# A change to a kernel

A Trainium2 kernel in Tile for eight cores. Each change is traced through the code before it is run; then its result is given, and at the end why.

## The inputs

From the reference program:

~~~python
D_MODEL = 1024
BATCH = 1
SEQ = 1024
DEPTH = 1
DN_HEAD_DIM = 128
DN_WIDTH = D_MODEL // 2
DN_HEADS = DN_WIDTH // DN_HEAD_DIM
SHORT_CONV = 4
GLA_VAL_DIM = 128
GLA_WIDTH = D_MODEL - DN_WIDTH
GLA_HEADS = GLA_WIDTH // GLA_VAL_DIM
GLA_KEY_DIM = GLA_VAL_DIM // 2
GLA_GATE_RANK = 16
GLA_TAU = 16.0
MIX_WIDTH = DN_WIDTH + GLA_WIDTH
IN_SPLITS = (DN_WIDTH, DN_WIDTH, DN_WIDTH, DN_WIDTH, DN_HEADS, DN_HEADS,
             GLA_HEADS * GLA_KEY_DIM, GLA_HEADS * GLA_KEY_DIM, GLA_WIDTH, GLA_WIDTH, GLA_GATE_RANK)
IN_WIDTH = sum(IN_SPLITS)
CHUNK = 64
D_FF = 2816
FFN_CONV = 3
ALPHA = (2.0 * DEPTH) ** 0.25
BETA_INIT = (8.0 * DEPTH) ** -0.25
EPS = 1e-6
kernel_name = "hybrid_deltanet_gla_convffn_deepnorm_adaln"
_first_inputs = setup_float32
_narrow_inputs = setup_float32
~~~

The reference program's inputs, by name, type and shape, before any split over the cores:

~~~text
x: bfloat16 [1, 1024, 1024]
c: bfloat16 [1, 1024]
ln0_g: bfloat16 [1024]
ln0_b: bfloat16 [1024]
w_ada: bfloat16 [1, 1024, 6144]
b_ada: bfloat16 [1, 6144]
w_in: bfloat16 [1, 1024, 3608]
dn_conv: bfloat16 [1, 4, 1536]
dn_a_log: bfloat16 [1, 4]
dn_dt_bias: bfloat16 [1, 4]
dn_norm_g: bfloat16 [1, 128]
gla_w_gate2: bfloat16 [1, 16, 256]
gla_b_gate: bfloat16 [1, 256]
gla_norm_g: bfloat16 [1, 128]
w_o: bfloat16 [1, 1024, 1024]
ln1_g: bfloat16 [1, 1024]
ln1_b: bfloat16 [1, 1024]
ffn_w_up: bfloat16 [1, 1024, 5632]
ffn_conv: bfloat16 [1, 3, 5632]
ffn_conv_b: bfloat16 [1, 5632]
ffn_w_down: bfloat16 [1, 2816, 1024]
ln2_g: bfloat16 [1, 1024]
ln2_b: bfloat16 [1, 1024]
~~~

## The kernel

This version passes the check below. Parts that the changes do not touch are left out, as marked.

~~~python
import numpy as np
import ml_dtypes
import concourse.bass as bass
from concourse import mybir
from concourse.libnrt import PhysicalAddress, get_dma_mask_from_physical, logical_to_physical_core_id
BF = mybir.dt.bfloat16
F32 = mybir.dt.float32
AF = mybir.ActivationFunctionType
ALU = mybir.AluOpType
AX = mybir.AxisListType
GROUPS = [list(range(8))]
ALPHA = 2.0 ** 0.25
EPS = 1e-6
NFF = 22
def input_shard_spec():
    r8 = ("core_a", "core_b", "hbm")
    hd = ("core_b", "hbm")
    return {
        "c": (None, r8),
        "w_ada": (None, r8, None),
        "dn_a_log": (None, hd),
        "gla_w_gate2": (None, None, hd),
        "gla_b_gate": (None, hd),
    }
LIMIT = 206 * 1024
LIFE = {
    "cf": (0, 1), "sumB": (4, 4), "xxx": (0, 0), "st": (0, 0), "mv": (0, 0), "hst": (0, 0), "lnv": (0, 0), "rs": (0, 0), "th": (0, 0), "sumA": (0, 0), "t8": (0, 0), "hTh": (0, 1), "rhs2": (0, 2), "brow": (0, 1), "yd": (0, 1), "spd": (0, 1), "junk2": (4, 4), "tb": (4, 4), "sso": (4, 4), "ft": (4, 4), "ftl": (4, 4), "st2": (7, 7), "y2": (7, 7),  "id0": (0, 9), "dum": (0, 0), "acs": (0, 0), "cb": (0, 7), "wupA": (0, 6), "wupB": (1, 6), "wdn": (5, 7), "wo": (4, 5),
    "r0T": (0, 5), "zg": (3, 4), "g2b": (0, 9), "b2b": (0, 9), "gtb": (0, 9),
    "wada": (0, 3), "xs": (0, 0), "xh": (0, 0), "xn": (0, 0), "xnh": (0, 0), "xr": (0, 4), "hT": (0, 3),
    "v1": (0, 0), "v2": (0, 0), "v3": (0, 4), "wqkv": (0, 1), "wgqk": (0, 3), "wzvg": (0, 3), "wgt": (0, 0),
    "ng": (0, 3), "diag": (0, 3), "gT": (0, 1), "ya": (0, 0), "sp": (0, 1), "laU": (0, 1), "dec": (0, 1),
    "dinc": (0, 3), "dstr": (0, 2), "E1": (0, 1), "E2": (0, 3), "E3": (0, 3), "E4": (0, 3), "pre": (0, 3),
    "KT": (1, 3), "QT": (1, 3), "K": (1, 3), "Q": (1, 3), "V": (1, 3), "vg": (0, 4), "sz": (0, 1),
    "qdm": (0, 3), "qd": (0, 4), "qg": (0, 4), "kdm": (0, 3), "gkT": (0, 3), "gkd": (0, 3), "gat": (0, 4),
    "Sx": (1, 4), "gS": (1, 3), "gSb": (1, 4), "sq": (1, 2), "sqT": (1, 2), "szv": (0, 3), "ez": (3, 3), "orow": (3, 4), "dfT": (3, 4), "gSin": (2, 4), "rxg": (2, 4), "kd": (1, 3), "vk": (1, 3), "deG": (1, 3),
    "N": (2, 2), "att": (2, 4), "SP": (3, 4), "rx": (3, 4), "Sin": (2, 4), "junk": (4, 4), "oz": (4, 4),
    "send": (4, 4), "recv": (2, 5), "oT": (4, 5), "dgt": (0, 0),
    "vv": (5, 5), "ony": (5, 5), "mean": (5, 5), "msq": (5, 5), "var": (5, 5), "rstd": (5, 5), "xc": (5, 5), "xt": (5, 6),
    "h1": (5, 6), "x1T": (5, 7), "act": (6, 7), "x1": (7, 7), "y2": (7, 7), "fin": (7, 8), "allo": (7, 8),
    "X4": (2, 3), "u": (3, 4), "nw": (3, 3), "AT": (3, 3), "QeT": (3, 4), "QPT": (3, 4),
}
def _consts():
# ... lines 43 to 46 left out
    one = np.ones((128, 128), np.float32)
# ... lines 48 to 50 left out
    ).astype(np.float32)
    ident = np.eye(128, dtype=np.float32)
    def bd(k):
        return ((r // k) == (c // k)).astype(np.float32)
    masks = [ident, up, (r < c).astype(np.float32), bd(8)]
    for k in (8, 16, 32, 64):
        masks.append(-(bd(2 * k) - bd(k)) * up)
    b16 = np.concatenate(masks, axis=1).astype(ml_dtypes.bfloat16)
    fl = np.zeros((8, 128, 2), np.float32)
    for p in range(8):
        fl[p, :, 0] = 1.0 if p >= 4 else 0.0
        fl[p, :, 1] = 1.0 if p > 0 else 0.0
    return f32, b16, fl
def _route(arm, src, dst):
    base = arm.logical - arm.logical % 8
    a, b = (logical_to_physical_core_id(base + r, arm.pa.node_id) for r in (src, dst))
    p = PhysicalAddress.from_phys(b)
    return p.pnc, arm.pa.rid, get_dma_mask_from_physical(a, b)
def kernel(tc, ins, outs):
    nc = tc.nc
# ... lines 71 to 74 left out
    fl_d = nc.inline_tensor(flnp, name="cflag")
    pid = nc.partition_id()
    s = pid // 4
    h = pid % 4
    x = ins["x"][0]
    w_in = ins["w_in"][0].rearrange("(k p) n -> p k n", p=128)
    with tc.sbuf_pool(name="pers", bufs=1) as P, tc.psum_pool(name="ps", bufs=4) as PP:
        placed = []
        def ps(dt=F32, tag="mm"):
            return PP.tile([128, 2048 // (4 if dt == F32 else 2)], dt, name=tag, tag=tag)
        def pf(dt=F32):
            return ps(dt, "fl")
        def sb(name, shape, dt=BF, life=None):
            b, d = life or LIFE.get(name, (0, 9))
            n = 1
            for v_ in shape[1:]:
                n *= v_
            n = -(-n * (4 if dt == F32 else 2) // 64) * 64
            off = 0
            for o_, sz_, b_, d_ in sorted(placed):
                if b <= d_ and b_ <= d and off + n > o_ and o_ + sz_ > off:
                    off = o_ + sz_
            assert off + n <= LIMIT, (name, off, n, sorted(placed))
            placed.append((off, n, b, d))
            return P.tile(shape, dt, name=name, offset=off)
        cf = sb("cf", [128, 768], F32)
        cb = sb("cb", [128, 8, 128])
        ident = sb("id0", [128, 128])[:]
        flag = sb("flag", [128, 2], F32)
        U, LG, ONE = cf[:, 0:128], cf[:, 128:256], cf[:, 256:384]
        UMU = cf[:, 384:640]
        LG16 = cf[:, 640:768]
        m_inc, m_str, m_bd8 = cb[:, 1, :], cb[:, 2, :], cb[:, 3, :]
        halfm = sb("halfm", [128, 8], F32)
        halfp = sb("halfp", [128, 4], F32)
        epst = sb("epst", [128, 1], F32)
        wupA = sb("wupA", [128, 4, 5632])
        wupB = sb("wupB", [128, 4, 5632])
        wdn = sb("wdn", [128, NFF, 1024])
        wo = sb("wo", [128, 8, 1024])
        r0T = sb("r0T", [128, 8, 160])
# ... lines 116 to 118 left out
        cv3 = sb("cv3", [128, 44], F32)
        modA = sb("modA", [128, 16], F32)
        modB = sb("modB", [128, 32], F32)
        def after(inst, others):
            inst = getattr(inst, "ins", inst)
            for o_ in others:
                tc.add_manual_dep(inst, getattr(o_, "ins", o_).name, mybir.DependencyInfo(mybir.DependencyClass.NoSync, mybir.DependencyReason.DATA), reason="table order")
        def table(name, others):
            after(nc.scalar.preload_act_table_set(name), others)
        exps, silus = [], []
# ... lines 129 to 137 left out
        v3 = sb("v3", [44, 128])
# ... lines 139 to 148 left out
        def rows(name):
            return ins[name].rearrange("o (j p) -> (o j) p", p=128) if len(ins[name].shape) == 2 else ins[name].rearrange("(j p) -> j p", p=128)
# ... lines 151 to 155 left out
        dum = sb("dum", [128, 512])
# ... lines 157 to 177 left out
        def warm(n, src=None):
            pt = pf()
            for _ in range(n):
                nc.tensor.matmul(pt[:], dum[:, 0:128], dum[:] if src is None else src, start=True, stop=True)
        warm(8)
        b_adaT = cv1[:, 0:48]
        g0, b0 = cv1[:, 48:56], cv1[:, 56:64]
        g1, b1 = cv1[:, 64:72], cv1[:, 72:80]
        fcb = cv1[:, 80:124]
        with tc.manual_schedule(engines={mybir.EngineType.PE, mybir.EngineType.DVE, mybir.EngineType.Activation}):
# ... lines 188 to 195 left out
            st = sb("st", [128, 3, 2, 6], F32)
            mv = sb("mv", [128, 4, 2], F32)
            hst = sb("hst", [5, 6], F32)
            acs = sb("acs", [128, 1024])
            rs = sb("rs", [128, 4], F32)
            lnv = sb("lnv", [128, 4], F32)
            def act_stats(src, n, mean, ssq, sm):
                nc.scalar.activation(acs[0:n, :], src, AF.Identity, accum_out=sm)
                nc.scalar.activation(mean, sm, AF.Copy, scale=-1.0 / 1024)
                nc.scalar.activation(acs[0:n, :], src, AF.Square, bias=mean, accum_out=ssq)
# ... lines 206 to 209 left out
            def ada(j0, j1, name, gate, gate2=None):
# ... lines 211 to 219 left out
                with tc.collective(replica_groups=GROUPS, shared_outs=[every[:]], sems=1) as cc:
                    cc.remote_dma_broadcast_einops(every[:], mine[:], remote_sem=cc.sems[0], repeat="R p f -> S p R f")
                    if gate is not None:
                        nc.gpsimd.tensor_copy(gate, mine[:, 0:1])
                    cc.wait_inc(cc.sems[0], 16, acquire=[every[:]])
                return every
            for c in range(2):
# ... lines 227 to 270 left out
            def trn(c):
                for k in range(8):
                    nc.tensor.transpose(ptk[k // 2][:, (k % 2) * 512 + c * 128:(k % 2) * 512 + (c + 1) * 128], xn[:, c, k * 128:(k + 1) * 128], ident)
# ... lines 274 to 287 left out
            sumA = sb("sumA", [128, 16], F32)
# ... lines 289 to 292 left out
            t8 = sb("t8", [128, 8], F32)
# ... lines 294 to 301 left out
            hTh = sb("hTh", [128, 8, 4])
            def bc8(ap, n):
                return ap.unsqueeze(2).to_broadcast((128, 8, n))
            for k in range(8):
# ... lines 306 to 309 left out
            xhT = sb("xhT", [128, 8, 5], F32)
            nc.vector.tensor_copy(xhT[:], pth3[:, :, 0:5])
            th = sb("th", [128, 8, 3], F32)
            nc.vector.tensor_tensor(th[:], xhT[:, :, 0:3], bc8(S1[:], 3), op=ALU.mult)
            nc.vector.tensor_tensor(hTh[:, :, 0:3], th[:], bc8(B1[:], 3), op=ALU.add)
        def f4(t):
            return t.rearrange("p c f -> p (c f)")
        def bc4(m, n=128):
            return m.unsqueeze(1).to_broadcast((m.shape[0], 4, n))
# ... lines 319 to 321 left out
        brow = sb("brow", [1, 72], F32)
# ... lines 323 to 334 left out
        xr = sb("xr", [128, 1024])
        nc.gpsimd.tensor_copy(xr[:], xn[:, bass.ds(h, 1), :].rearrange("p o f -> p (o f)"))
        pre = sb("pre", [128, 3, 516])
        def proj(i):
            pt = pf()
            for k in range(8):
                nc.tensor.matmul(pt[:], wqkv[:, i, k, :], hT[:, k, :], start=k == 0, stop=k == 7)
            if i:
                nc.vector.tensor_copy(pre[:, i, 4:516], pt[:])
            else:
                nc.scalar.copy(pre[:, i, 4:516], pt[:])
        vg = sb("vg", [128, 4, 128])
        sz = sb("szv", [128, 4, 256])
        def zvg(c):
            pt = pf()
            for k in range(8):
                nc.tensor.matmul(pt[:, 0:384], hT[:, k, c * 128:(c + 1) * 128], wzvg[:, k, :], start=k == 0, stop=k == 7)
            nc.vector.tensor_copy(vg[:, c, :], pt[:, 256:384])
            silus.append(nc.scalar.activation(sz[:, c, :], pt[:, 0:256], AF.Silu))
        KT = sb("KT", [128, 512])
        QT = sb("QT", [128, 512])
        K = sb("K", [128, 4, 128])
        Q = sb("Q", [128, 4, 128])
        V = sb("V", [128, 4, 128])
        def convT(i, dT):
            pt = pf()
            for j in range(4):
                nc.tensor.matmul(pt[:], diag[:, 3 * j + i, :], pre[:, i, 1 + j:513 + j], start=j == 0, stop=j == 3)
            silus.append(nc.scalar.activation(dT[:], pt[:], AF.Silu))
        def convR(i, dR):
            pt = pf()
            for c in range(4):
                for j in range(4):
                    nc.tensor.matmul(pt[:, c * 128:(c + 1) * 128], pre[:, i, 1 + j + 128 * c:129 + j + 128 * c], diag[:, 3 * j + i, :], start=j == 0, stop=j == 3)
            silus.append(nc.scalar.activation(f4(dR[:]), pt[:], AF.Silu))
# ... lines 370 to 376 left out
        with tc.manual_schedule(engines={mybir.EngineType.PE}):
# ... lines 378 to 386 left out
            yd = sb("yd", [128, 32], F32)
            spd = sb("spd", [128, 4, 8], F32)
# ... lines 389 to 462 left out
            N = sb("N", [128, 4, 128])
# ... lines 464 to 471 left out
        def nt(name):
            return sb(name, [128, 4, 128], life=LIFE.get(name, (2, 2)))
        ib = bc4(ident)
        ib2 = ident.unsqueeze(1).to_broadcast((128, 2, 128))
        T = {n: nt(n) for n in ("Nd", "NdT", "INdT", "N2", "A2", "N2T", "A4", "WT", "X0", "XT0", "Z0", "X1", "XT1", "X4")}
# ... lines 477 to 486 left out
        rqs = sb("rqs", [128, 4], F32)
# ... lines 488 to 494 left out
        def mm(g, lhs, rhs, eye=False):
            pt = ps()
            for i in range(2):
                c = 2 * g + i
                o_ = pt[:, i * 128:(i + 1) * 128]
                if eye:
                    nc.tensor.matmul(o_, ident, ident, start=True, stop=False)
                nc.tensor.matmul(o_, lhs[:, c, :], rhs[:, c, :], start=not eye, stop=True)
            return pt[:, 0:256].rearrange("p (c f) -> p c f", f=128)
        def inv(g):
            sl = slice(2 * g, 2 * g + 2)
            A, D = nc.scalar.copy, nc.vector.tensor_copy
            E, F = (A, D) if g == 0 else (D, A)
# ... lines 508 to 574 left out
        def run(gens):
            while gens:
                for g in list(gens):
                    try:
                        next(g)
                    except StopIteration:
                        gens.remove(g)
# ... lines 582 to 585 left out
        convR(0, Q)
        evB = ada(16, 48, "B", wupA[:, 0, 0:1])
        wup_d = ins["ffn_w_up"][0].rearrange("(k p) n -> p k n", p=128)
        wdn_d = ins["ffn_w_down"][0].rearrange("(k p) n -> p k n", p=128)
        for k in range(4):
            q1.dma_start(out=wupA[:, k, :], in_=wup_d[:, k, :])
        for c in range(4):
            zvg(c)
        table("natural_log_exp_and_others", silus)
        run([filler()])
        for c in range(4):
            if c:
                nc.gpsimd.tensor_tensor(Pg[:, c:c + 1], Pg[:, c - 1:c], E3[:, c - 1, 127:128], op=ALU.mult)
            else:
                nc.gpsimd.memset(Pg[:, 0:1], 1.0)
        nc.gpsimd.tensor_tensor(br[:], beta[:], rk, op=ALU.mult)
        nc.gpsimd.tensor_tensor(rkl[:], rk, eG[:, 4:8], op=ALU.mult)
        nc.gpsimd.tensor_scalar(nbr[:], br[:], -1.0, None, op0=ALU.mult)
        nc.gpsimd.tensor_scalar(rqs[:], rq, 128.0 ** -0.5, None, op0=ALU.mult)
        for c in range(4):
            nc.gpsimd.tensor_scalar(vk[:, c, 128:256], K[:, c, :], eG[:, c:c + 1], None, op0=ALU.mult)
            nc.gpsimd.tensor_scalar(vk[:, c, 0:128], V[:, c, :], ri[:, c:c + 1], None, op0=ALU.mult)
            nc.gpsimd.tensor_scalar(kd[:, c, :], K[:, c, :], rkl[:, c:c + 1], None, op0=ALU.mult)
        for k in range(4):
            q1.dma_start(out=wupB[:, k, :], in_=wup_d[:, 4 + k, :])
        X = T["X4"]
        pga = pf()
        p4 = pga[:].rearrange("p (c f) -> p c f", f=128)
        for c in range(4):
            nc.tensor.matmul(p4[0:64, c, :], kdm[:, c, 0:64], qdm[:, c, :], start=True, stop=True)
            nc.tensor.matmul(p4[64:128, c, 64:128], kdm[:, c, 64:128], qdm[:, c, 64:128], start=True, stop=True)
        pgs = pf()
        for c in range(4):
            nc.tensor.matmul(pgs[0:64, c * 128:(c + 1) * 128], gkd[:, c, :], vg[:, c, :], start=True, stop=True)
        u = nt("u")
        nw = nt("nw")
        AT = nt("AT")
        QeT = nt("QeT")
        pu = []
        for c in range(4):
            pt = ps()
            nc.tensor.matmul(pt[:, 0:256], X[:, c, :], vk[:, c, :], start=True, stop=True)
            nc.scalar.activation(nw[:, c, :], pt[:, 128:256], AF.Identity, scale=nbr[:, c:c + 1])
            nc.vector.tensor_scalar(u[:, c, :], pt[:, 0:128], br[:, c:c + 1], None, op0=ALU.mult)
            nc.gpsimd.tensor_scalar(deG[:, c, :], ident, eG[:, c:c + 1], None, op0=ALU.mult)
        nc.scalar.copy(gS[:, 0, :], pgs[0:64, 0:128])
        nc.scalar.copy(gSb[:, 0, :], pgs[0:64, 0:128])
        for c in range(4):
            pt = ps()
            nc.tensor.matmul(pt[:, 0:128], nw[:, c, :], kd[:, c, :], start=True, stop=True)
            nc.vector.scalar_tensor_tensor(AT[:, c, :], ident, eG[:, 8 + c:9 + c], pt[:, 0:128], op0=ALU.mult, op1=ALU.add)
        for c in range(1, 4):
            nc.vector.scalar_tensor_tensor(gS[:, c, :], gS[:, c - 1, :], E3[:, c, 127:128], pgs[0:64, c * 128:(c + 1) * 128], op0=ALU.mult, op1=ALU.add)
            if c < 3:
                nc.scalar.copy(gSb[:, c, :], gS[:, c, :])
            else:
                nc.scalar.copy(Sx[0:64, 128:256], gS[:, c, :])
        pkq = pf()
        for c in range(4):
            cc_ = slice(c * 128, (c + 1) * 128)
            nc.tensor.matmul(pkq[:, cc_], KT[:, cc_], QT[:, cc_], start=True, stop=True)
        SP = sb("SP", [128, 3, 256])
        for c in range(4):
            pt = ps()
            nc.tensor.matmul(pt[:, 0:128], kd[:, c, :], u[:, c, :], start=True, stop=c == 0)
            if c == 0:
                nc.tensor.matmul(pt[:, 128:256], AT[:, 0, :], ident, start=True, stop=True)
            elif c < 3:
                nc.tensor.matmul(pt[:, 0:128], AT[:, c, :], SP[:, c - 1, 0:128], start=False, stop=True)
                nc.tensor.matmul(pt[:, 128:256], AT[:, c, :], SP[:, c - 1, 128:256], start=True, stop=True)
            else:
                nc.tensor.matmul(pt[:, 0:128], AT[:, c, :], SP[:, c - 1, 0:128], start=False, stop=True)
            if c < 3:
                nc.vector.tensor_copy(SP[:, c, :], pt[:, 0:256])
            else:
                nc.vector.tensor_copy(Sx[:, 0:128], pt[:, 0:128])
            nc.scalar.activation(att[:, c, :], pkq[:, c * 128:(c + 1) * 128], AF.Identity, scale=rk[:, c:c + 1])
        Sin = sb("Sin", [128, 256])
        nc.gpsimd.memset(Sin[:], 0.0)
        with tc.collective(replica_groups=GROUPS, shared_outs=[Sin[:]], sems=1, alternate_barrier_sems=True) as cc:
            for arm in tc.SwitchCoreId([mybir.EngineType.Pool], n=512):
                me = arm.logical % 8
                if me < 4:
                    pnc, rid, mask = _route(arm, me, me + 4)
                    cc.remote_dma(Sin[:], Sx[:], remote_sem=cc.sems[0], pid=pnc, routing_id=rid, dma_engine_mask=mask)
                else:
                    cc.wait_entry_barrier(synchronizes=[Sin[:]])
                    cc.wait_inc(cc.sems[0], bin(_route(arm, me - 4, me)[2]).count("1"), acquire=[Sin[:]])
        nc.gpsimd.tensor_copy(wo[:, 0, 0:1], Sx[:, 0:1])
        q1.dma_start(out=wo[:], in_=ins["w_o"][0].rearrange("(k p) n -> p k n", p=128))
        nc.vector.tensor_tensor(att[:], att[:], dinc[:], op=ALU.mult)
        for c in range(4):
            pt = ps()
            nc.tensor.matmul(pt[:, 0:128], Q[:, c, :], deG[:, c, :], start=True, stop=False)
            nc.tensor.matmul(pt[:, 0:128], nw[:, c, :], att[:, c, :], start=False, stop=True)
            (nc.scalar.copy if c % 2 else nc.vector.tensor_copy)(QeT[:, c, :], pt[:, 0:128])
        nc.vector.tensor_tensor(gat[0:64], p4[0:64], m_inc[0:64].unsqueeze(1).to_broadcast((64, 4, 128)), op=ALU.mult)
        nc.vector.tensor_tensor(gat[64:128, :, 64:128], p4[64:128, :, 64:128], m_inc[64:128, 64:128].unsqueeze(1).to_broadcast((64, 4, 64)), op=ALU.mult)
        nc.gpsimd.tensor_tensor(zg[:].rearrange("p c a f -> p c (a f)"), sz[:], ng[:].rearrange("p a f -> p (a f)").unsqueeze(1).to_broadcast((128, 4, 256)), op=ALU.mult)
        QPT = nt("QPT")
        for c in range(1, 4):
            pt = pf()
            nc.tensor.matmul(pt[:, 0:128], SP[:, c - 1, 128:256], QeT[:, c, :], start=True, stop=True)
            nc.scalar.copy(QPT[:, c, :], pt[:, 0:128])
        for c in range(4):
            nc.scalar.activation(qg[:, c, :], qd[:, c, :], AF.Identity, scale=Pg[:, c:c + 1])
        g0a, b0a = sb("g0a", [128, 8], F32), sb("b0a", [128, 8], F32)
        nc.vector.tensor_scalar(g0a[:], g0, ALPHA, None, op0=ALU.mult)
        nc.vector.tensor_scalar(b0a[:], b0, ALPHA, None, op0=ALU.mult)
        pt = pf(BF)
        for k in range(8):
            nc.tensor.transpose(pt[:, k * 128:(k + 1) * 128], xr[:, k * 128:(k + 1) * 128], ident)
        for k in range(8):
            if k not in (3, 7):
                nc.scalar.activation(r0T[:, k, 0:128], pt[:, k * 128:(k + 1) * 128], AF.Identity, scale=g0a[:, k:k + 1], bias=b0a[:, k:k + 1])
            else:
                nc.vector.tensor_scalar(r0T[:, k, 0:128], pt[:, k * 128:(k + 1) * 128], g0a[:, k:k + 1], b0a[:, k:k + 1], op0=ALU.mult, op1=ALU.add)
        tr = sb("tr", [128, 8, 2], F32)
        nc.vector.tensor_tensor(tr[:], xhT[:, :, 3:5], bc8(g0a[:], 2), op=ALU.mult)
        nc.vector.tensor_tensor(r0T[:, :, 128:130], tr[:], bc8(b0a[:], 2), op=ALU.add)
        pcv = pf(BF)
        nc.tensor.transpose(pcv[:, 0:44], v3[:], ident[0:44, 0:44])
        nc.vector.tensor_copy(cv3[:], pcv[:, 0:44])
        sumB = sb("sumB", [128, 32], F32)
        nc.vector.tensor_reduce(sumB[:], evB[:].rearrange("p r j -> p j r"), axis=AX.X, op=ALU.add)
        nc.vector.tensor_tensor(modB[:], sumB[:], b_adaT[:, 16:48], op=ALU.add)
        gt1, gtf1 = sb("gt1", [128, 8], F32), sb("gtf1", [128, 8], F32)
        S2, B2 = sb("S2", [128, 8], F32), sb("B2", [128, 8], F32)
        tb = sb("tb", [128, 8], F32)
        nc.vector.tensor_scalar(gt1[:], modB[:, 0:8], 1.0, None, op0=ALU.add)
        nc.vector.tensor_scalar(gtf1[:], modB[:, 24:32], 1.0, None, op0=ALU.add)
        nc.vector.tensor_scalar(tb[:], modB[:, 16:24], 1.0, None, op0=ALU.add)
        nc.vector.tensor_tensor(S2[:], g1, tb[:], op=ALU.mult)
        nc.vector.tensor_tensor(tb[:], b1, tb[:], op=ALU.mult)
        nc.vector.tensor_tensor(B2[:], tb[:], modB[:, 8:16], op=ALU.add)
        S2h, B2h = sb("S2h", [128, 8], F32), sb("B2h", [128, 8], F32)
        nc.vector.tensor_scalar(S2h[:], S2[:], flag[:, 1:2], None, op0=ALU.mult)
        nc.vector.tensor_scalar(B2h[:], B2[:], flag[:, 1:2], None, op0=ALU.mult)
        g1a, b1a = sb("g1a", [128, 8], F32), sb("b1a", [128, 8], F32)
        nc.vector.tensor_scalar(g1a[:], g1, ALPHA, None, op0=ALU.mult)
        nc.vector.tensor_scalar(b1a[:], b1, ALPHA, None, op0=ALU.mult)
        gtb = sb("gtb", [128, 1024], life=(4, 7))
        dgt = sb("dgt", [128, 8, 128], life=(4, 5))
        for k in range(8):
            nc.gpsimd.tensor_scalar(dgt[:, k, :], ident, gtf1[:, k:k + 1], None, op0=ALU.mult)
        sso = sb("sso", [128, 4, 2], F32)
        ft = sb("ft", [128, 4, 2], F32)
        ftl = sb("ftl", [128, 4, 2], F32)
        junk = sb("junk", [128, 2, 128], F32)
        bst = sb("bst", [128, 2, 6], F32, life=(4, 4))
        bmv = sb("bmv", [128, 2, 2], F32, life=(4, 4))
        ftb = sb("ftb", [128, 2, 4], life=(4, 4))
        oz = sb("oz", [128, 4, 256])
        dfT = sb("dfT", [128, 2, 4, 128])
        po = [pf() for _ in range(4)]
        for c in range(4):
            d, g = po[c][:, 0:128], po[c][:, 128:256]
            nc.tensor.matmul(d, att[:, c, :], u[:, c, :], start=True, stop=False)
            if c > 0:
                nc.tensor.matmul(d, QeT[:, c, :], SP[:, c - 1, 0:128], start=False, stop=False)
            nc.tensor.matmul(g, gat[:, c, :], vg[:, c, :], start=False, stop=False)
            if c > 0:
                nc.tensor.matmul(g, qd[:, c, :], gSb[:, c - 1, :], start=False, stop=False)
        for c in range(4):
            d, g = po[c][:, 0:128], po[c][:, 128:256]
            nc.tensor.matmul(d, (QPT if c else QeT)[:, c, :], Sin[:, 0:128], start=False, stop=False)
            nc.tensor.matmul(g, qg[:, c, :], Sin[0:64, 128:256], start=False, stop=True)
            nc.vector.tensor_tensor(oz[:, c, :], po[c][:, 0:256], zg[:, c].rearrange("p a f -> p (a f)"), op=ALU.mult)
            nc.scalar.activation(junk[:, 0, :], d, AF.Square, scale=rqs[:, c:c + 1], accum_out=sso[:, c, 0:1])
            if c % 2:
                nc.scalar.activation(junk[:, 1, :], g, AF.Square, accum_out=sso[:, c, 1:2])
            else:
                nc.vector.bn_stats(bst[:, c // 2, :], g)
                nc.vector.bn_aggr(bmv[:, c // 2, :], bst[:, c // 2, :])
        nc.vector.tensor_tensor(bmv[:, :, 0], bmv[:, :, 0], bmv[:, :, 0], op=ALU.mult)
        nc.vector.tensor_tensor(bmv[:, :, 0], bmv[:, :, 0], bmv[:, :, 1], op=ALU.add)
        nc.vector.tensor_scalar(sso[:, 0:4:2, 1], bmv[:, :, 0], 128.0, None, op0=ALU.mult)
        nc.scalar.activation(f4(ftl[:]), f4(sso[:]), AF.Ln, scale=1.0 / 128, bias=epst[:])
        nc.scalar.activation(f4(ft[:]), f4(ftl[:]), AF.Exp, scale=-0.5)
        nc.vector.tensor_tensor(ftb[:, 0, :], ft[:, :, 0], rqs[:], op=ALU.mult)
        nc.vector.tensor_tensor(dfT[:, 0], ident.unsqueeze(1).to_broadcast((128, 4, 128)), ftb[:, 0, :].unsqueeze(2).to_broadcast((128, 4, 128)), op=ALU.mult)
        for c in range(4):
            if c < 2:
                nc.scalar.activation(dfT[:, 1, c, :], ident, AF.Identity, scale=ft[:, c, 1:2])
            else:
                nc.vector.tensor_scalar(dfT[:, 1, c, :], ident, ft[:, c, 1:2], None, op0=ALU.mult)
        send = sb("send", [128, 4, 2, 160])
        hal = sb("hal", [128, 2, 32], life=(4, 4))
        recv = sb("recv", [128, 2, 4, 160])
        nc.gpsimd.memset(recv[:, :, :, 128:160], 0.0)
        for j in range(2):
            pt = ps()
            for c in range(4):
                nc.tensor.matmul(pt[:, c * 128:(c + 1) * 128], oz[:, c, j * 128:(j + 1) * 128], dfT[:, j, c, :], start=True, stop=True)
            src = pt[:].rearrange("p (c f) -> p c f", f=128)
            E = nc.vector.tensor_copy if j else nc.scalar.copy
            E(send[:, :, j, 0:128], src)
            E(send[:, 1:4, j, 128:130], src[:, 0:3, 126:128])
            E(hal[:, j, 0:2], src[:, 3, 126:128])
        with tc.collective(replica_groups=GROUPS, shared_outs=[recv[:]], sems=1, alternate_barrier_sems=True) as cc:
            for arm in tc.SwitchCoreId([mybir.EngineType.Pool], n=512):
                me = arm.logical % 8
                b_, hh = me // 4 * 4, me % 4
                for j in range(2):
                    for c in range(4):
                        pnc, rid, mask = _route(arm, me, b_ + c)
                        n = 130 if c else 128
                        cc.remote_dma(recv[:, j, hh, 0:n], send[:, c, j, 0:n], remote_sem=cc.sems[0], pid=pnc, routing_id=rid, dma_engine_mask=mask)
                    if b_ == 0:
                        pnc, rid, mask = _route(arm, me, 4)
                        cc.remote_dma(recv[:, j, hh, 128:130], hal[:, j, 0:2], remote_sem=cc.sems[0], pid=pnc, routing_id=rid, dma_engine_mask=mask)
                src_ = [b_ + r for r in range(4)] + ([0, 1, 2, 3] if me == 4 else [])
                cc.wait_inc(cc.sems[0], 2 * sum(bin(_route(arm, r, me)[2]).count("1") for r in src_), acquire=[recv[:]])
        nc.gpsimd.tensor_copy(wdn[:, 0, 0:1], recv[:, 0, 0, 0:1])
        for k in range(0, NFF, 2):
            q1.dma_start(out=wdn[:, k:k + 2, :], in_=wdn_d[:, k:k + 2, :])
        pt = pf()
        for _ in range(9):
            nc.tensor.matmul(pt[:], ident, send[:, :, 1, 0:128], start=True, stop=True)
        vv = sb("vv", [128, 8, 2, 160])
        ony = sb("ony", [128, 128])
        nc.gpsimd.memset(ony[:], 1.0 / 1024)
        for D in range(8):
            pt = ps()
            for k in range(8):
                nc.tensor.matmul(pt[:, 0:130], wo[:, k, D * 128:(D + 1) * 128], recv[:, k // 4, k % 4, 0:130], start=k == 0, stop=k == 7)
            nc.vector.scalar_tensor_tensor(vv[:, D, 0, 0:130], pt[:, 0:130], gt1[:, D:D + 1], r0T[:, D, 0:130], op0=ALU.mult, op1=ALU.add)
            nc.scalar.activation(vv[:, D, 1, 0:130], vv[:, D, 0, 0:130], AF.Square)
            if D in (2, 4):
                i = D // 4
                pb_ = pf()
                nc.tensor.matmul(pb_[:], onm[:], dgt[:, 4 * i:4 * i + 4, :].rearrange("p k f -> p (k f)"), start=True, stop=True)
                nc.scalar.copy(gtb[:, i * 512:(i + 1) * 512], pb_[:])
        pst = ps()
        for D in range(8):
            nc.tensor.matmul(pst[:, 0:260].rearrange("p (a f) -> p a f", f=130), ony[:], vv[:, D, :, 0:130], start=D == 0, stop=D == 7)
        mean = sb("mean", [128, 130])
        msq = sb("msq", [128, 130], F32)
        var = sb("var", [128, 130], F32)
        rstd = sb("rstd", [128, 130])
        nc.vector.tensor_copy(mean[:], pst[:, 0:130])
        nc.scalar.activation(msq[:], pst[:, 0:130], AF.Square)
        nc.vector.scalar_tensor_tensor(var[:], pst[:, 130:260], EPS, msq[:], op0=ALU.add, op1=ALU.subtract)
        nc.scalar.activation(msq[:], var[:], AF.Ln)
        rexp = nc.scalar.activation(rstd[:], msq[:], AF.Exp, scale=-0.5)
        table("silu_and_others", [rexp])
        xc = sb("xc", [128, 8, 160])
        xt = sb("xt", [128, 8, 160])
        h1 = sb("h1", [128, 8, 160])
        for lo, hi, E in ((0, 3, nc.vector), (6, 8, nc.gpsimd), (3, 6, nc.vector)):
            E.tensor_tensor(xc[:, lo:hi, 0:130], vv[:, lo:hi, 0, 0:130], mean[:].unsqueeze(1).to_broadcast((128, hi - lo, 130)), op=ALU.subtract)
        for lo, hi, E in ((0, 2, nc.vector), (6, 8, nc.gpsimd), (2, 6, nc.vector)):
            E.tensor_tensor(xt[:, lo:hi, 0:130], xc[:, lo:hi, 0:130], rstd[:].unsqueeze(1).to_broadcast((128, hi - lo, 130)), op=ALU.mult)
        thh = sb("thh", [128, 8, 2], F32, life=(5, 5))
        for k in range(8):
            if k in (1, 4, 6):
                nc.scalar.activation(h1[:, k, 2:130], xt[:, k, 0:128], AF.Identity, scale=S2[:, k:k + 1], bias=B2[:, k:k + 1])
            else:
                nc.vector.tensor_scalar(h1[:, k, 2:130], xt[:, k, 0:128], S2[:, k:k + 1], B2[:, k:k + 1], op0=ALU.mult, op1=ALU.add)
        nc.vector.tensor_tensor(thh[:], xt[:, :, 128:130], S2h[:].unsqueeze(2).to_broadcast((128, 8, 2)), op=ALU.mult)
        nc.vector.tensor_tensor(h1[:, :, 0:2], thh[:], B2h[:].unsqueeze(2).to_broadcast((128, 8, 2)), op=ALU.add)
        x1T = sb("x1T", [128, 8, 128])
        for k in range(8):
            nc.gpsimd.tensor_scalar(x1T[:, k, :], xt[:, k, 0:128], g1a[:, k:k + 1], b1a[:, k:k + 1], op0=ALU.mult, op1=ALU.add)
        ring = {}
        def wk(nm):
            if nm not in ring:
                ring[nm] = [[sb("%s%d" % (nm, i_), [128, 128], life=(6, 6)) for i_ in range(4)], 0]
            lst = ring[nm]
            lst[1] += 1
            return lst[0][lst[1] % 4]
        act = sb("act", [128, NFF, 128])
        fsil = []
        def conv(o_, j, dst):
            t0 = wk("t0")
            t1 = wk("t1")
            nc.scalar.activation(t0[:], o_[:, 2:130], AF.Identity, scale=cv3[:, j:j + 1], bias=fcb[:, j:j + 1])
            nc.vector.scalar_tensor_tensor(t1[:], o_[:, 1:129], cv2[:, 44 + j:45 + j], t0[:], op0=ALU.mult, op1=ALU.add)
            nc.vector.scalar_tensor_tensor(dst, o_[:, 0:128], cv2[:, j:j + 1], t1[:], op0=ALU.mult, op1=ALU.add)
        for i in range(NFF):
            pts = []
            for a, j in enumerate((i, NFF + i)):
                pt = pf() if a else ps()
                pts.append(pt)
                for k in range(8):
                    nc.tensor.matmul(pt[:, 0:130], (wupA if k < 4 else wupB)[:, k % 4, j * 128:(j + 1) * 128], h1[:, k, 0:130], start=k == 0, stop=k == 7)
            gg = wk("gg")
            vl = wk("vl")
            sg = wk("sg")
            conv(pts[0][:, 0:130], i, gg[:])
            fsil.append(nc.scalar.activation(sg[:], gg[:], AF.Silu))
            conv(pts[1][:, 0:130], NFF + i, vl[:])
            nc.gpsimd.tensor_tensor(act[:, i, :], sg[:], vl[:], op=ALU.mult)
        x1 = sb("x1", [128, 1024])
        pt = ps(BF)
        for k in range(8):
            nc.tensor.transpose(pt[:, k * 128:(k + 1) * 128], x1T[:, k, :], ident)
        nc.scalar.copy(x1[:], pt[:])
        g2b = sb("g2b", [128, 1024], life=(7, 9))
        b2b = sb("b2b", [128, 1024], life=(7, 9))
        q1.dma_start(out=g2b[:], in_=ins["ln2_g"][:, :].to_broadcast((128, 1024)))
        q1.dma_start(out=b2b[:], in_=ins["ln2_b"][:, :].to_broadcast((128, 1024)))
        table("natural_log_exp_and_others", fsil)
        y2 = sb("y2", [128, 1024], life=(7, 7))
        yt = sb("yt", [128, 1024], life=(7, 7))
        yn = sb("yn", [128, 1024], life=(7, 7))
        st2 = sb("st2", [128, 5, 6], F32)
        mv2 = sb("mv2", [128, 2], F32)
        rs2 = sb("rs2", [128, 2], F32)
# ... lines 895 to 898 left out
        for d in range(5):
            pt = ps()
            sl = slice(edges[d], edges[d + 1])
            n = edges[d + 1] - edges[d]
            for k in range(NFF):
                nc.tensor.matmul(pt[:, 0:n], act[:, k, :], wdn[:, k, sl], start=k == 0, stop=k == NFF - 1)
            nc.vector.tensor_tensor(yt[:, sl], pt[:, 0:n], gtb[:, sl], op=ALU.mult)
            nc.vector.tensor_tensor(y2[:, sl], yt[:, sl], x1[:, sl], op=ALU.add)
            nc.vector.bn_stats(st2[:, d, :], y2[:, sl])
        cuts = ((0, 256), (256, 512), (512, 1024))
        nmr = sb("nmr", [128, 1], F32)
        nc.vector.bn_aggr(mv2[:], st2[:])
        nc.scalar.activation(rs2[:, 0:1], mv2[:, 1:2], AF.Ln, bias=epst[:])
        nc.scalar.activation(rs2[:, 1:2], rs2[:, 0:1], AF.Exp, scale=-0.5)
        with tc.manual_schedule(engines={mybir.EngineType.DVE}):
            for a, b in cuts[:2]:
                nc.vector.scalar_tensor_tensor(yn[:, a:b], y2[:, a:b], mv2[:, 0:1], g2b[:, a:b], op0=ALU.subtract, op1=ALU.mult)
            nc.vector.scalar_tensor_tensor(nmr[:], mv2[:, 0:1], -1.0, rs2[:, 1:2], op0=ALU.mult, op1=ALU.mult)
            nc.scalar.activation(yn[:, 512:1024], y2[:, 512:1024], AF.Identity, scale=rs2[:, 1:2], bias=nmr[:])
            for a, b in cuts[:2]:
                nc.vector.scalar_tensor_tensor(fin[:, a:b], yn[:, a:b], rs2[:, 1:2], b2b[:, a:b], op0=ALU.mult, op1=ALU.add)
            sl = slice(512, 1024)
            nc.vector.tensor_tensor(yn[:, sl], yn[:, sl], g2b[:, sl], op=ALU.mult)
            nc.vector.tensor_tensor(fin[:, sl], yn[:, sl], b2b[:, sl], op=ALU.add)
        with tc.collective(replica_groups=GROUPS, shared_outs=[allo[:]], sems=3) as cc:
            for arm in tc.SwitchCoreId([mybir.EngineType.Pool], n=512):
                me = arm.logical % 8
                pnc, rid, mask = _route(arm, me, 0)
                for i, (a, b) in enumerate(cuts):
                    cc.remote_dma(allo[:, me, a:b], fin[:, a:b], remote_sem=cc.sems[i], pid=pnc, routing_id=rid, dma_engine_mask=mask)
                if me == 0:
                    n = sum(bin(_route(arm, r, 0)[2]).count("1") for r in range(8))
                    for i, (a, b) in enumerate(cuts):
                        cc.wait_inc(cc.sems[i], n, acquire=[allo[:, :, a:b]])
        o3 = outs[0][0].rearrange("(r p) f -> p r f", p=128)
        for i, (a, b) in enumerate(cuts):
            (nc.sync if i % 2 else nc.scalar).dma_start(out=o3[:, :, a:b], in_=allo[:, :, a:b])
~~~

## The check

Each version is built for the chip and then run in the instruction-level simulator with its race detector on. The run must end, and the outputs must be finite and agree with the reference within bounds. A version can fail by a data race, a semaphore race, a deadlock, NaN or inf, wrong values, a read of memory that it has not written, or a refusal by the build. The simulator fills memory that was never written with NaN and refuses most reads of bytes that still belong to an earlier tile. Tile gives a tile its slot at its first write; tiles of one tag take their slots in the order in which the code first writes them, while other ready work may be reordered; a deadlock over slots is found when the kernel is built.

## Change 1, to the kernel above

~~~diff
--- before.py
+++ after.py
@@ -660,6 +660,17 @@
             else:
                 nc.vector.tensor_copy(Sx[:, 0:128], pt[:, 0:128])
             nc.scalar.activation(att[:, c, :], pkq[:, c * 128:(c + 1) * 128], AF.Identity, scale=rk[:, c:c + 1])
+        g0a, b0a = sb("g0a", [128, 8], F32), sb("b0a", [128, 8], F32)
+        nc.vector.tensor_scalar(g0a[:], g0, ALPHA, None, op0=ALU.mult)
+        nc.vector.tensor_scalar(b0a[:], b0, ALPHA, None, op0=ALU.mult)
+        pt = pf(BF)
+        for k in range(8):
+            nc.tensor.transpose(pt[:, k * 128:(k + 1) * 128], xr[:, k * 128:(k + 1) * 128], ident)
+        for k in range(8):
+            nc.scalar.activation(r0T[:, k, 0:128], pt[:, k * 128:(k + 1) * 128], AF.Identity, scale=g0a[:, k:k + 1], bias=b0a[:, k:k + 1])
+        tr = sb("tr", [128, 8, 2], F32)
+        nc.vector.tensor_tensor(tr[:], xhT[:, :, 3:5], bc8(g0a[:], 2), op=ALU.mult)
+        nc.vector.tensor_tensor(r0T[:, :, 128:130], tr[:], bc8(b0a[:], 2), op=ALU.add)
         Sin = sb("Sin", [128, 256])
         nc.gpsimd.memset(Sin[:], 0.0)
         with tc.collective(replica_groups=GROUPS, shared_outs=[Sin[:]], sems=1, alternate_barrier_sems=True) as cc:
@@ -689,23 +700,6 @@
             nc.scalar.copy(QPT[:, c, :], pt[:, 0:128])
         for c in range(4):
             nc.scalar.activation(qg[:, c, :], qd[:, c, :], AF.Identity, scale=Pg[:, c:c + 1])
-        g0a, b0a = sb("g0a", [128, 8], F32), sb("b0a", [128, 8], F32)
-        nc.vector.tensor_scalar(g0a[:], g0, ALPHA, None, op0=ALU.mult)
-        nc.vector.tensor_scalar(b0a[:], b0, ALPHA, None, op0=ALU.mult)
-        pt = pf(BF)
-        for k in range(8):
-            nc.tensor.transpose(pt[:, k * 128:(k + 1) * 128], xr[:, k * 128:(k + 1) * 128], ident)
-        for k in range(8):
-            if k not in (3, 7):
-                nc.scalar.activation(r0T[:, k, 0:128], pt[:, k * 128:(k + 1) * 128], AF.Identity, scale=g0a[:, k:k + 1], bias=b0a[:, k:k + 1])
-            else:
-                nc.vector.tensor_scalar(r0T[:, k, 0:128], pt[:, k * 128:(k + 1) * 128], g0a[:, k:k + 1], b0a[:, k:k + 1], op0=ALU.mult, op1=ALU.add)
-        tr = sb("tr", [128, 8, 2], F32)
-        nc.vector.tensor_tensor(tr[:], xhT[:, :, 3:5], bc8(g0a[:], 2), op=ALU.mult)
-        nc.vector.tensor_tensor(r0T[:, :, 128:130], tr[:], bc8(b0a[:], 2), op=ALU.add)
-        pcv = pf(BF)
-        nc.tensor.transpose(pcv[:, 0:44], v3[:], ident[0:44, 0:44])
-        nc.vector.tensor_copy(cv3[:], pcv[:, 0:44])
         sumB = sb("sumB", [128, 32], F32)
         nc.vector.tensor_reduce(sumB[:], evB[:].rearrange("p r j -> p j r"), axis=AX.X, op=ALU.add)
         nc.vector.tensor_tensor(modB[:], sumB[:], b_adaT[:, 16:48], op=ALU.add)
@@ -714,16 +708,6 @@
         tb = sb("tb", [128, 8], F32)
         nc.vector.tensor_scalar(gt1[:], modB[:, 0:8], 1.0, None, op0=ALU.add)
         nc.vector.tensor_scalar(gtf1[:], modB[:, 24:32], 1.0, None, op0=ALU.add)
-        nc.vector.tensor_scalar(tb[:], modB[:, 16:24], 1.0, None, op0=ALU.add)
-        nc.vector.tensor_tensor(S2[:], g1, tb[:], op=ALU.mult)
-        nc.vector.tensor_tensor(tb[:], b1, tb[:], op=ALU.mult)
-        nc.vector.tensor_tensor(B2[:], tb[:], modB[:, 8:16], op=ALU.add)
-        S2h, B2h = sb("S2h", [128, 8], F32), sb("B2h", [128, 8], F32)
-        nc.vector.tensor_scalar(S2h[:], S2[:], flag[:, 1:2], None, op0=ALU.mult)
-        nc.vector.tensor_scalar(B2h[:], B2[:], flag[:, 1:2], None, op0=ALU.mult)
-        g1a, b1a = sb("g1a", [128, 8], F32), sb("b1a", [128, 8], F32)
-        nc.vector.tensor_scalar(g1a[:], g1, ALPHA, None, op0=ALU.mult)
-        nc.vector.tensor_scalar(b1a[:], b1, ALPHA, None, op0=ALU.mult)
         gtb = sb("gtb", [128, 1024], life=(4, 7))
         dgt = sb("dgt", [128, 8, 128], life=(4, 5))
         for k in range(8):
@@ -734,7 +718,6 @@
         junk = sb("junk", [128, 2, 128], F32)
         bst = sb("bst", [128, 2, 6], F32, life=(4, 4))
         bmv = sb("bmv", [128, 2, 2], F32, life=(4, 4))
-        ftb = sb("ftb", [128, 2, 4], life=(4, 4))
         oz = sb("oz", [128, 4, 256])
         dfT = sb("dfT", [128, 2, 4, 128])
         po = [pf() for _ in range(4)]
@@ -762,13 +745,17 @@
         nc.vector.tensor_scalar(sso[:, 0:4:2, 1], bmv[:, :, 0], 128.0, None, op0=ALU.mult)
         nc.scalar.activation(f4(ftl[:]), f4(sso[:]), AF.Ln, scale=1.0 / 128, bias=epst[:])
         nc.scalar.activation(f4(ft[:]), f4(ftl[:]), AF.Exp, scale=-0.5)
-        nc.vector.tensor_tensor(ftb[:, 0, :], ft[:, :, 0], rqs[:], op=ALU.mult)
-        nc.vector.tensor_tensor(dfT[:, 0], ident.unsqueeze(1).to_broadcast((128, 4, 128)), ftb[:, 0, :].unsqueeze(2).to_broadcast((128, 4, 128)), op=ALU.mult)
-        for c in range(4):
-            if c < 2:
+        nc.vector.tensor_tensor(ft[:, :, 0], ft[:, :, 0], rqs[:], op=ALU.mult)
+        for c in range(4):
+            nc.vector.tensor_scalar(dfT[:, 0, c, :], ident, ft[:, c, 0:1], None, op0=ALU.mult)
+        for c in range(4):
+            if c < 3:
                 nc.scalar.activation(dfT[:, 1, c, :], ident, AF.Identity, scale=ft[:, c, 1:2])
             else:
-                nc.vector.tensor_scalar(dfT[:, 1, c, :], ident, ft[:, c, 1:2], None, op0=ALU.mult)
+                nc.gpsimd.tensor_scalar(dfT[:, 1, c, :], ident, ft[:, c, 1:2], None, op0=ALU.mult)
+        pt = ps()
+        for _ in range(6):
+            nc.tensor.matmul(pt[:], ident, oz[:, 1:3, :].rearrange("p c f -> p (c f)"), start=True, stop=True)
         send = sb("send", [128, 4, 2, 160])
         hal = sb("hal", [128, 2, 32], life=(4, 4))
         recv = sb("recv", [128, 2, 4, 160])
@@ -782,25 +769,40 @@
             E(send[:, :, j, 0:128], src)
             E(send[:, 1:4, j, 128:130], src[:, 0:3, 126:128])
             E(hal[:, j, 0:2], src[:, 3, 126:128])
-        with tc.collective(replica_groups=GROUPS, shared_outs=[recv[:]], sems=1, alternate_barrier_sems=True) as cc:
+        with tc.collective(replica_groups=GROUPS, shared_outs=[recv[:]], sems=2, alternate_barrier_sems=True) as cc:
             for arm in tc.SwitchCoreId([mybir.EngineType.Pool], n=512):
                 me = arm.logical % 8
                 b_, hh = me // 4 * 4, me % 4
+                loc = 0
                 for j in range(2):
-                    for c in range(4):
-                        pnc, rid, mask = _route(arm, me, b_ + c)
-                        n = 130 if c else 128
-                        cc.remote_dma(recv[:, j, hh, 0:n], send[:, c, j, 0:n], remote_sem=cc.sems[0], pid=pnc, routing_id=rid, dma_engine_mask=mask)
+                    todo = [(b_ + c, recv[:, j, hh, 0:130 if c else 128], send[:, c, j, 0:130 if c else 128]) for c in range(4)]
                     if b_ == 0:
-                        pnc, rid, mask = _route(arm, me, 4)
-                        cc.remote_dma(recv[:, j, hh, 128:130], hal[:, j, 0:2], remote_sem=cc.sems[0], pid=pnc, routing_id=rid, dma_engine_mask=mask)
+                        todo.append((4, recv[:, j, hh, 128:130], hal[:, j, 0:2]))
+                    for dst, o_, i_ in todo:
+                        pnc, rid, mask = _route(arm, me, dst)
+                        cc.remote_dma(o_, i_, remote_sem=cc.sems[0], pid=pnc, routing_id=rid, dma_engine_mask=mask, local_sem=cc.sems[1])
+                        loc += bin(mask).count("1")
                 src_ = [b_ + r for r in range(4)] + ([0, 1, 2, 3] if me == 4 else [])
                 cc.wait_inc(cc.sems[0], 2 * sum(bin(_route(arm, r, me)[2]).count("1") for r in src_), acquire=[recv[:]])
+                cc.wait_inc(cc.sems[1], loc, acquire_for_writing=[send[:], hal[:]], block_collective=True)
         nc.gpsimd.tensor_copy(wdn[:, 0, 0:1], recv[:, 0, 0, 0:1])
         for k in range(0, NFF, 2):
             q1.dma_start(out=wdn[:, k:k + 2, :], in_=wdn_d[:, k:k + 2, :])
+        pcv = ps(BF)
+        nc.tensor.transpose(pcv[:, 0:44], v3[:], ident[0:44, 0:44])
+        nc.vector.tensor_copy(cv3[:], pcv[:, 0:44])
+        nc.vector.tensor_scalar(tb[:], modB[:, 16:24], 1.0, None, op0=ALU.add)
+        nc.vector.tensor_tensor(S2[:], g1, tb[:], op=ALU.mult)
+        nc.vector.tensor_tensor(tb[:], b1, tb[:], op=ALU.mult)
+        nc.vector.tensor_tensor(B2[:], tb[:], modB[:, 8:16], op=ALU.add)
+        S2h, B2h = sb("S2h", [128, 8], F32), sb("B2h", [128, 8], F32)
+        nc.vector.tensor_scalar(S2h[:], S2[:], flag[:, 1:2], None, op0=ALU.mult)
+        nc.vector.tensor_scalar(B2h[:], B2[:], flag[:, 1:2], None, op0=ALU.mult)
+        g1a, b1a = sb("g1a", [128, 8], F32), sb("b1a", [128, 8], F32)
+        nc.vector.tensor_scalar(g1a[:], g1, ALPHA, None, op0=ALU.mult)
+        nc.vector.tensor_scalar(b1a[:], b1, ALPHA, None, op0=ALU.mult)
         pt = pf()
-        for _ in range(9):
+        for _ in range(5):
             nc.tensor.matmul(pt[:], ident, send[:, :, 1, 0:128], start=True, stop=True)
         vv = sb("vv", [128, 8, 2, 160])
         ony = sb("ony", [128, 128])
@@ -819,16 +821,21 @@
         pst = ps()
         for D in range(8):
             nc.tensor.matmul(pst[:, 0:260].rearrange("p (a f) -> p a f", f=130), ony[:], vv[:, D, :, 0:130], start=D == 0, stop=D == 7)
+        for _ in range(2):
+            pt = pf()
+            for _ in range(5):
+                nc.tensor.matmul(pt[:], ident, vv[:, 4:8, 1, 0:128], start=True, stop=True)
+        m32 = sb("m32", [128, 130], F32, life=(5, 5))
         mean = sb("mean", [128, 130])
         msq = sb("msq", [128, 130], F32)
         var = sb("var", [128, 130], F32)
         rstd = sb("rstd", [128, 130])
-        nc.vector.tensor_copy(mean[:], pst[:, 0:130])
-        nc.scalar.activation(msq[:], pst[:, 0:130], AF.Square)
+        nc.vector.tensor_copy(m32[:], pst[:, 0:130])
+        nc.scalar.copy(mean[:], m32[:])
+        nc.vector.tensor_tensor(msq[:], m32[:], m32[:], op=ALU.mult)
         nc.vector.scalar_tensor_tensor(var[:], pst[:, 130:260], EPS, msq[:], op0=ALU.add, op1=ALU.subtract)
         nc.scalar.activation(msq[:], var[:], AF.Ln)
-        rexp = nc.scalar.activation(rstd[:], msq[:], AF.Exp, scale=-0.5)
-        table("silu_and_others", [rexp])
+        nc.scalar.activation(rstd[:], msq[:], AF.Exp, scale=-0.5)
         xc = sb("xc", [128, 8, 160])
         xt = sb("xt", [128, 8, 160])
         h1 = sb("h1", [128, 8, 160])
@@ -837,13 +844,16 @@
         for lo, hi, E in ((0, 2, nc.vector), (6, 8, nc.gpsimd), (2, 6, nc.vector)):
             E.tensor_tensor(xt[:, lo:hi, 0:130], xc[:, lo:hi, 0:130], rstd[:].unsqueeze(1).to_broadcast((128, hi - lo, 130)), op=ALU.mult)
         thh = sb("thh", [128, 8, 2], F32, life=(5, 5))
+        hacts = []
         for k in range(8):
-            if k in (1, 4, 6):
-                nc.scalar.activation(h1[:, k, 2:130], xt[:, k, 0:128], AF.Identity, scale=S2[:, k:k + 1], bias=B2[:, k:k + 1])
+            if k in (1, 4, 6, 7):
+                hacts.append(nc.scalar.activation(h1[:, k, 2:130], xt[:, k, 0:128], AF.Identity, scale=S2[:, k:k + 1], bias=B2[:, k:k + 1]))
             else:
                 nc.vector.tensor_scalar(h1[:, k, 2:130], xt[:, k, 0:128], S2[:, k:k + 1], B2[:, k:k + 1], op0=ALU.mult, op1=ALU.add)
-        nc.vector.tensor_tensor(thh[:], xt[:, :, 128:130], S2h[:].unsqueeze(2).to_broadcast((128, 8, 2)), op=ALU.mult)
-        nc.vector.tensor_tensor(h1[:, :, 0:2], thh[:], B2h[:].unsqueeze(2).to_broadcast((128, 8, 2)), op=ALU.add)
+            if k == 3:
+                nc.vector.tensor_tensor(thh[:], xt[:, :, 128:130], S2h[:].unsqueeze(2).to_broadcast((128, 8, 2)), op=ALU.mult)
+                nc.vector.tensor_tensor(h1[:, :, 0:2], thh[:], B2h[:].unsqueeze(2).to_broadcast((128, 8, 2)), op=ALU.add)
+        table("silu_and_others", hacts)
         x1T = sb("x1T", [128, 8, 128])
         for k in range(8):
             nc.gpsimd.tensor_scalar(x1T[:, k, :], xt[:, k, 0:128], g1a[:, k:k + 1], b1a[:, k:k + 1], op0=ALU.mult, op1=ALU.add)
~~~

### Trace

1. Hunks in diff order.
 - Hunk 1 moves `g0a`, `b0a`, `pt = pf(BF)`, the eight `xr` transposes, `r0T` and `tr` ahead of the `Sin` collective. All eight `r0T` writes go to ScalarE. It touches tag `fl`.
 - Hunk 2 deletes the old copy and the `pcv` transpose that fills `cv3`.
 - Hunk 3 deletes the `tb`, `S2`, `B2`, `S2h`, `B2h`, `g1a`, `b1a` arithmetic.
 - Hunk 4 drops `ftb`.
 - Hunk 5 scales `ft[:, :, 0]` in place, builds `dfT` per chunk with one Pool write, and adds six spare matmuls from `oz` on tag `mm`.
 - Hunk 6 gives the `recv` collective a second semaphore, then places `pcv` (now on `mm`) and the hunk 3 arithmetic after the `wdn` loads. Nine spare matmuls become five.
 - Hunk 7 adds ten spare matmuls on two `fl` tiles, adds `m32`, and rewrites `mean` and `msq`.
 - Hunk 8 moves the halo rows to k = 3, gives k = 7 to ScalarE, and moves the silu table preload behind `hacts`.

2. Does the earlier `pf(BF)` run out of `fl` slots? The pool has four. Even if `pga`, `pgs`, `pkq` and the new `pt` were all live together, that would be exactly four. `pgs` is last read by the `gS` loop, `pkq` by `att`, and `pt` by `r0T`. The later `QPT` tiles need a released slot, and those readers all precede them and need nothing from `QPT`. `pga` is freed by the two `gat` products, also before `QPT`. The four `po` tiles follow. No wait points backwards.

3. Are the moved operands written in time? `g0` and `b0` are `cv1` columns, `xr` is copied from `xn`, and `xhT` is filled in the first phase. The transposes write 1024 bf16, 2048 bytes, one bank, and every run is even. For k = 0, 3 and 7, ScalarE reads columns 0:128, 384:512 and 896:1024. The halo columns 128:130 are still written by DVE. `r0T` is complete.

4. Does the in-place `ft` edit damage the second column? `ft[:, :, 0]` is one column of two. `dfT[:, 1, c, :]` reads `ft[:, c, 1:2]`, which is untouched. `dfT[:, 0, c, :]` is `ident` times a float32 per-partition scalar, the same product without the bf16 rounding that `ftb` gave. For c = 0 to 2 ScalarE writes the gate half, and for c = 3 Pool does, with SBUF operands only. All eight blocks are written before the `oz` products.

5. The spare `oz[:, 1:3, :]` matmul has 2 × 256 = 512 columns, one fp32 bank, and each one starts afresh. `oz` chunks 1 and 2 are written in the `po` loop. The tile has no reader, so its slot is freed by its last matmul.

6. Does the new collective count balance? For `me` = 0 the list has four core destinations plus the halo to core 4, for two j: ten DMAs. `loc` adds the mask bits of each, and each names `local_sem=cc.sems[1]`. For `me` = 5 there are eight DMAs, and `loc` sums eight masks. The receive side keeps 2 × the mask bits of its sources. Core 4 has eight sources and two DMAs from each, its halo included, while core 0 has four. The totals agree, and the two semaphores have separate waits. The second wait covers `send` and `hal` before any rewrite, so sources cannot be overwritten under a pending read.

7. Are slices preserved? For c = 0, `0:130 if c else 128` parses as `0:(130 if c else 128)`, so 128 columns, and 130 for c = 1 to 3. The halo of core 4 comes from `hal`, and core 0 keeps the zeros of the `recv` memset. These are the ranges of the old code.

8. Does moving reads beyond `wdn` collide with lifetimes? `v3` lives (0, 4), `tb` lives (4, 4) and `wdn` lives (5, 7), so `sb` may put either inside `wdn`. From the printed sizes, `wdn` starts at 5632 + 2 × 45056 = 95744 and ends at 140800. `v3` may well sit there, but its exact place depends on left-out lines. Code order is now `wdn[:, 0, 0:1]` first, then the `v3` transpose and the first write of `tb`.

9. Does that form a cycle for `v3`? The `wdn` write would wait for the release of `v3`, which waits for the transpose. The transpose needs `v3`, `ident` and an `mm` slot, and those slots are released by the `send` copies. Nothing there needs `wdn`. It closes as a delay.

10. For `tb` a cycle is conceivable: if `wdn` took the bytes first, `tb` would wait for the last down-projection, which needs `h1`, hence `S2`, hence `tb`. The `wdn` copy, however, reads `recv[:, 0, 0, 0:1]`, acquired only after the exchange. The first `tb` write reads only `modB`, ready long before. The two have different tags, so code order does not bind their first writes, and ready work may go ahead. `tb` then takes its slot and finishes before `wdn`. This rests on an overlap not printed and on the schedule, so it stays a risk rather than a finding.

11. `pcv = ps(BF)` writes 44 bf16 columns from a 44-partition input, an even count. `cv3` is first read in `conv`, much later. `S2`, `B2`, `S2h`, `B2h`, `g1a` and `b1a` are all written before `thh`, `h1` and `x1T`. The four late `sb` calls take 64 bytes each and `m32` takes 576. The total cannot be formed.

12. Is the new statistics path sound? `m32` copies `pst[:, 0:130]`, `mean` is its bf16 copy, and `msq` is its square in float32. `var` reads one PSUM input and one SBUF input. The Trainium skill's PSUM page allows a VectorE instruction only one tensor input from PSUM, and the rewrite keeps to that. ScalarE no longer reads the `pst` bank. The ten spare matmuls read `vv[:, 4:8, 1, 0:128]`, which the `Square` calls wrote, 512 columns each.

13. Could the silu set load before `Ln` and `Exp`? The preload follows all of `hacts`. Each of those reads `xt`, which needs `rstd`. The Trainium skill's ScalarE page says cheap functions such as identity and copy are in every set, so the `conv` Identity calls stay legal. For k = 0, 2, 3, 5 DVE writes `h1`, and for 1, 4, 6, 7 ScalarE does. The halo at k = 3 needs all of `xt`, whose three ranges 0:2, 6:8 and 2:6 are already issued.

14. Weighing: no certain fault was found in counts, slots, operands or first writes. The riskiest new access is the late first write of `tb` after `wdn` in code. It is closed by the `wdn` copy's dependence on `recv` while `tb` needs only `modB`. Should it fail, a slot deadlock would come first; a refusal for space in the late `sb` calls is a lesser risk. The forecast is a pass.

Verdict before the run: it passes the check (chance of passing: 66 in 100).

### Result

The version deadlocked.

~~~text
concourse.bass_interp.DeadlockException: Deadlock detected!
Tile allo_8474 (needed by I-8475, InstMemset from kernel.py::907) is waiting for a slot of tag 'offset=17920 bytes=16384 bufs=1 align_bytes=32' of pool 'pers' (bufs=1); live tiles on the bytes of that tag's free slots: wupA_114.
Tile g2b_8462 (needed by I-8464, InstDMACopy from kernel.py::896) is waiting for a slot of tag 'offset=5632 bytes=2048 bufs=1 align_bytes=32' of pool 'pers' (bufs=1); live tiles on the bytes of that tag's free slots: wupA_114.
Tile b2b_8463 (needed by I-8465, InstDMACopy from kernel.py::897) is waiting for a slot of tag 'offset=7680 bytes=2048 bufs=1 align_bytes=32' of pool 'pers' (bufs=1); live tiles on the bytes of that tag's free slots: wupA_114.
Tile tb_1929 (needed by I-7681, InstTensorScalarPtr from kernel.py::794) is waiting for a slot of tag 'offset=95872 bytes=32 bufs=1 align_bytes=32' of pool 'pers' (bufs=1); live tiles on the bytes of that tag's free slots: wdn_116.
If tiles on the same bytes must be live at the same time, give one of them other bytes, for example with offset= or a larger ring window.
Core 0, ins I-7682, InstTensorTensor from kernel.py::795 deadlocked waiting for instruction I-7681, InstTensorScalarPtr from kernel.py::794 to complete in instruction I-7682
Core 0, ins I-7683, InstTensorTensor from kernel.py::796 deadlocked waiting for instruction I-7681, InstTensorScalarPtr from kernel.py::794 to complete in instruction I-7683
Core 0, ins I-7683, InstTensorTensor from kernel.py::796 deadlocked waiting for instruction I-7682, InstTensorTensor from kernel.py::795 to complete in instruction I-7683
Core 0, ins I-7684, InstTensorTensor from kernel.py::797 deadlocked waiting for instruction I-7683, InstTensorTensor from kernel.py::796 to complete in instruction I-7684
Core 0, ins I-7687, InstTensorScalarPtr from kernel.py::799 deadlocked waiting for instruction I-7682, InstTensorTensor from kernel.py::795 to complete in instruction I-7687
[cut]
~~~

## Trying a fix

Step 10 of the trace met this cycle and wrongly ruled it out. The message puts `tb`, 32 bytes at 95872, on bytes of live `wdn`; line 794 is its first write, behind `wdn[:, 0, 0:1]` in code. Different tags do not free that order: overlapping tiles placed by offset keep their first writes in program order. So `tb` waits for the down-projection, which needs `act`, `h1`, `S2` (line 795) and `tb`. Lines 796, 797 and 799 follow from it; `allo`, `g2b` and `b2b` only wait for `wupA`, held by the same stopped `h1`. The rest is cut. The move of the `tb` arithmetic behind the loads set it off. A repair can put the first write of `tb` before that of `wdn`; moving its four lines keeps them after the exchange. `v3` is written early and needs no mending.

~~~diff
--- before.py
+++ after.py
@@ -786,4 +786,8 @@
                 cc.wait_inc(cc.sems[0], 2 * sum(bin(_route(arm, r, me)[2]).count("1") for r in src_), acquire=[recv[:]])
                 cc.wait_inc(cc.sems[1], loc, acquire_for_writing=[send[:], hal[:]], block_collective=True)
+        nc.vector.tensor_scalar(tb[:], modB[:, 16:24], 1.0, None, op0=ALU.add)
+        nc.vector.tensor_tensor(S2[:], g1, tb[:], op=ALU.mult)
+        nc.vector.tensor_tensor(tb[:], b1, tb[:], op=ALU.mult)
+        nc.vector.tensor_tensor(B2[:], tb[:], modB[:, 8:16], op=ALU.add)
         nc.gpsimd.tensor_copy(wdn[:, 0, 0:1], recv[:, 0, 0, 0:1])
         for k in range(0, NFF, 2):
@@ -792,8 +796,4 @@
         nc.tensor.transpose(pcv[:, 0:44], v3[:], ident[0:44, 0:44])
         nc.vector.tensor_copy(cv3[:], pcv[:, 0:44])
-        nc.vector.tensor_scalar(tb[:], modB[:, 16:24], 1.0, None, op0=ALU.add)
-        nc.vector.tensor_tensor(S2[:], g1, tb[:], op=ALU.mult)
-        nc.vector.tensor_tensor(tb[:], b1, tb[:], op=ALU.mult)
-        nc.vector.tensor_tensor(B2[:], tb[:], modB[:, 8:16], op=ALU.add)
         S2h, B2h = sb("S2h", [128, 8], F32), sb("B2h", [128, 8], F32)
         nc.vector.tensor_scalar(S2h[:], S2[:], flag[:, 1:2], None, op0=ALU.mult)
~~~

With the four lines first, `wdn` waits for the last use of `tb`, which needs only `modB`, `g1` and `b1`; nothing there needs `wdn`. No `sb` call moves, so placements and the space total stay. The `v3` transpose still follows `wdn` in code, but needs only a free `mm` slot. The remaining risk is a second fault hidden by the deadlock, chiefly the new `local_sem` count `loc` with its blocking wait, or a value bound. A pass is likely. Chance of passing: 86 in 100.

The patched version passed the check.

The run confirms that moving the first write of `tb` ahead of `wdn` closes the circle; the patched version was not run on a chip. The patch cures the fault and gives up only the place of four lines behind the `wdn` loads. That `v3` "is written early" rests on left-out lines. Its transpose does not need "only a free `mm` slot": it also reads `v3` and `ident`. No other place needs mending.

## Why change 1 failed

What decides the case is the rule for tiles placed by offset that overlap: their first writes keep program order, and each waits for the last use of the tiles written earlier on its bytes. `sb` lets `tb`, declared `(4, 4)`, share bytes with `wdn`, declared `(5, 7)`. In the kernel before change 1 every use of `tb` stands before the `wdn` write, so `wdn` waited for `tb`.

On a chip. The build stops while the instructions are being ordered, so no program exists and nothing reaches a chip.

The trace in hindsight. Step 10 went wrong, and step 14 repeated it. Step 10 named the circle and then closed it with "The two have different tags, so code order does not bind their first writes". Early readiness of `modB` cannot help: for overlapping tiles placed by offset, code order does bind the first writes, whatever their tags.

The overlap itself was not printed before the run, and disjoint lives only allow shared bytes, but they were enough to show that `sb` could place `tb` on `wdn`: `"tb": (4, 4)` ends before `"wdn": (5, 7)` begins, yet the moved code first writes and reads `tb` after `wdn` is written. The declared life was simply false after the move.

Step 9's contrast holds: if `v3` shares those bytes and is written before `wdn`, then `wdn` waits for it. The patched version leaves that part as it was.

To carry over. When a change moves a tile's first write past the first write of another tile, compare the declared lives that decide their bytes: if those lives let the two tiles share bytes, and the release of the tile that is now written first depends on the moved uses, expect a slot deadlock wherever the bytes do overlap. Early readiness of the moved write does not close it.
